# A change to a kernel

A Trainium2 kernel in raw Bass. Each change is traced through the code before it is run; then its result is given, and at the end why.

## The inputs

From the reference program:

~~~python
D_MODEL = 1024
BATCH = 1
SEQ = 2048
DEPTH = 2
DEC_BATCH = 1
DEC_SEQ = 64
PAST_LEN = 2048
CHUNK = 64
N_A_LAYERS = DEPTH // 2
N_B_LAYERS = DEPTH - N_A_LAYERS
D_RNN = D_MODEL
GATE_BLOCK = 256
N_GATE_BLOCKS = D_RNN // GATE_BLOCK
CONV_W = 4
LRU_C = 8.0
HEAD_DIM = 64
N_HEADS = D_MODEL // HEAD_DIM
N_KV = 2
GROUP = N_HEADS // N_KV
WINDOW = 128
WIN_CHUNKS = WINDOW // CHUNK
EPS = 1e-6
NEG = -1e30
kernel_name = "yoco_rglru_swa_sink_stream_step"
_drawn_inputs = setup_inputs
def setup_inputs(seed: int = 0) -> dict:
    key = jax.random.key(seed)
    ks = jax.random.split(key, 32)
    f32 = jnp.float32
    nrm = lambda k, shape, scale: jax.random.normal(k, shape, f32) * scale
    u = jax.random.uniform(ks[14], (N_A_LAYERS, D_RNN), f32, 0.9, 0.999)
    return {
        "x_prompt": nrm(ks[0], (BATCH, SEQ, D_MODEL), 1.0),
        "x_sample": nrm(ks[1], (DEC_BATCH, DEC_SEQ, D_MODEL), 1.0),
        "state_conv": nrm(ks[2], (N_A_LAYERS, DEC_BATCH, CONV_W - 1, D_RNN), 1.0),
        "state_rglru": nrm(ks[3], (N_A_LAYERS, DEC_BATCH, D_RNN), 0.5),
        "cache_k_win": nrm(ks[4], (DEC_BATCH, WINDOW, N_KV, HEAD_DIM), 1.0),
        "cache_v_win": nrm(ks[5], (DEC_BATCH, WINDOW, N_KV, HEAD_DIM), 1.0),
        "norm_a": 1.0 + nrm(ks[6], (N_A_LAYERS, D_MODEL), 0.02),
        "w_in_a": nrm(ks[7], (N_A_LAYERS, D_MODEL, 2 * D_RNN), D_MODEL ** -0.5),
        "conv_w": nrm(ks[8], (N_A_LAYERS, CONV_W, D_RNN), CONV_W ** -0.5),
        "conv_b": nrm(ks[9], (N_A_LAYERS, D_RNN), 0.02),
        "w_gate_x": nrm(ks[10], (N_A_LAYERS, N_GATE_BLOCKS, GATE_BLOCK, GATE_BLOCK), GATE_BLOCK ** -0.5),
        "b_gate_x": nrm(ks[11], (N_A_LAYERS, D_RNN), 0.02),
        "w_gate_a": nrm(ks[12], (N_A_LAYERS, N_GATE_BLOCKS, GATE_BLOCK, GATE_BLOCK), GATE_BLOCK ** -0.5),
        "b_gate_a": nrm(ks[13], (N_A_LAYERS, D_RNN), 0.02),
        "lru_lambda": jnp.log(u) - jnp.log1p(-u),
        "w_out_a": nrm(ks[15], (N_A_LAYERS, D_RNN, D_MODEL), D_RNN ** -0.5),
        "norm_kv": 1.0 + nrm(ks[16], (D_MODEL,), 0.02),
        "w_kv": nrm(ks[17], (D_MODEL, 2 * N_KV * HEAD_DIM), D_MODEL ** -0.5),
        "k_norm": 1.0 + nrm(ks[18], (HEAD_DIM,), 0.02),
        "norm_b": 1.0 + nrm(ks[19], (N_B_LAYERS, D_MODEL), 0.02),
        "w_in_b": nrm(ks[20], (N_B_LAYERS, D_MODEL, 2 * N_HEADS * HEAD_DIM), D_MODEL ** -0.5),
        "q_norm": 1.0 + nrm(ks[21], (N_B_LAYERS, HEAD_DIM), 0.02),
        "sinks": nrm(ks[22], (N_B_LAYERS, N_HEADS), 0.5),
        "w_out_b": nrm(ks[23], (N_B_LAYERS, N_HEADS * HEAD_DIM, D_MODEL), (N_HEADS * HEAD_DIM) ** -0.5),
    }
def setup_inputs(seed=0):
    import zlib
    import numpy as np
    out = dict(_drawn_inputs(seed))
    spreads = {}
    factors = {'b_gate_x': 7.186,
     'b_gate_a': 8.0,
     'norm_kv': 2.853,
     'k_norm': 2.835,
     'norm_b': 8.0,
     'q_norm': 8.0,
     'sinks': 8.0}
    for name, (base, spread) in spreads.items():
        noise = np.random.default_rng([zlib.crc32(name.encode()), seed]).standard_normal(out[name].shape)
        drawn = base * np.exp(spread * noise) if base else spread * noise
        out[name] = __import__('jax').numpy.asarray(drawn.astype(out[name].dtype))
    for name, factor in factors.items():
        out[name] = (out[name] * factor).astype(out[name].dtype)
    return out
~~~

## The kernel

This version passes the check below. Parts that the changes do not touch are left out, as marked.

~~~python
from contextlib import ExitStack
import concourse.bass as bass
from concourse import mybir
from concourse.alu_op_type import AluOpType as ALU
F32 = mybir.dt.float32
F32R = mybir.dt.float32r
ACT = mybir.ActivationFunctionType
AX = mybir.AxisListType
P = 128
D = 1024
NB = D // P
SAMPLE = 64
PROMPT = 2048
TOTAL = SAMPLE + PROMPT
WINDOW = 128
CHUNK = 64
HEAD = 64
# ... lines 18 to 20 left out
PT = 352
PN = TOTAL // PT
RT = 264
RN = TOTAL // RT
AT = 256
AN = PROMPT // AT
# ... lines 27 to 42 left out
def run_steps(eng, first, end, last, body):
# ... lines 44 to 48 left out
    for s in range(end, last):
# ... lines 50 to 54 left out
def build(nc, A):
    stack = ExitStack()
    with stack:
        def sem(name):
            return stack.enter_context(nc.semaphore(name))
# ... lines 60 to 71 left out
        ident = sb("ident", [P, P])
# ... lines 73 to 85 left out
        banks = [stack.enter_context(nc.psum_tensor(f"bank{i}", [P, 512], F32)) for i in range(4, 8)]
        s_banks = stack.enter_context(nc.psum_tensor("s_banks", [P, 4, 512], F32))
        bank = [s_banks[:, i, :] for i in range(4)] + [b[:, :] for b in banks]
# ... lines 89 to 92 left out
        w_high = sem("w_high")
        w_split = sem("w_split")
# ... lines 95 to 111 left out
        def project_memory(tag, heads):
            with ExitStack() as own:
# ... lines 114 to 116 left out
                m.banks = [bank[(0 if heads else 4) + i] for i in range(4)]
                m.sum_bank = bank[4 if heads else 0]
# ... lines 119 to 200 left out
        r.resid_done = sem("r_resid_done")
        r.x1_high = sem("r_x1_high")
        r.x1_low = sem("r_x1_low")
        r.sq_done = sem("r_sq_done")
        r.sq_added = sem("r_sq_added")
        r.kv_mm = sem("r_kv_mm")
        r.ms_done = sem("r_ms_done")
        r.std_done = sem("r_std_done")
        r.rstd_done = sem("r_rstd_done")
        r.kv_read = sem("r_kv_read")
        r.k2_done = sem("r_k2_done")
        r.kms_done = sem("r_kms_done")
        r.kstd_done = sem("r_kstd_done")
        r.krec_done = sem("r_krec_done")
        r.k_done = sem("r_k_done")
        r.v_stored = sem("r_v_stored")
        r.k_stored = sem("r_k_stored")
        r.x1_free = sem("r_x1_free")
        b1 = project_memory("b1", True)
        b1.first_weights, b1.next_units = False, 8
        b1.source, b1.dst, b1.unit, b1.gain = A["x1"], (A["qn"], A["sgb"]), U_B1, G_B
        mid.close()
        with ExitStack() as own:
            b = tensors(own)
            m = Parts()
            m.y_hi = [b(f"m_y_hi{i}", [P, NB, AT + SAMPLE], F32R) for i in range(2)]
            m.y_lo = [b(f"m_y_lo{i}", [P, NB, AT + SAMPLE], F32R) for i in range(2)]
            m.xres = b("m_xres", [P, 2, AT + SAMPLE])
            m.out = b("m_out", [P, 2, AT + SAMPLE])
            m.pt_a = b("m_pt_a", [P, 512])
            m.nmax = b("m_nmax", [P, 2, 4])
            m.nm = b("m_nm", [P, 2, 4])
            m.sm = b("m_sm", [P, 2, 4])
            m.es = b("m_es", [P, 2, 4])
            m.den = b("m_den", [P, 2, 4])
            m.dsum = b("m_dsum", [P, 2, 4])
            m.rden = b("m_rden", [P, 2, 4])
            used = (4 * NB + 4) * (AT + SAMPLE) + 512 + 7 * 8
            b("m_gap", [P, 2 * SLOTS_B * D - used])
            m.q = [b(f"m_q{i}", [P, AT // CHUNK, NB, CHUNK]) for i in range(2)]
            m.k = [b(f"m_k{i}", [P, 2, WINDOW + AT]) for i in range(2)]
            m.vt = [b(f"m_vt{i}", [P, WINDOW + AT]) for i in range(2)]
# ... lines 243 to 251 stand in the diff
        m.k_scaled = sem("m_k_scaled")
        m.s_done = sem("m_s_done")
        m.max_done = sem("m_max_done")
        m.nm_done = sem("m_nm_done")
        m.sm_done = sem("m_sm_done")
        m.exp_done = sem("m_exp_done")
        m.es_done = sem("m_es_done")
        m.dsum_done = sem("m_dsum_done")
        m.rden_done = sem("m_rden_done")
        m.p_done = sem("m_p_done")
        m.t_done = sem("m_t_done")
        m.pta_done = sem("m_pta_done")
        m.ptb_done = sem("m_ptb_done")
        m.pv_done = sem("m_pv_done")
        m.y_done = sem("m_y_done")
        m.y_high = sem("m_y_high")
        m.y_low = sem("m_y_low")
        m.vt_done = sem("m_vt_done")
        m.va_done = sem("m_va_done")
        m.vb_done = sem("m_vb_done")
        m.out_done = sem("m_out_done")
# ... lines 273 to 279 stand in the diff
        def load_input(eng, m, s, blk):
            nx = m.x.shape[1]
            need(eng, m.x_lo, NB * s + blk + 1 - nx)
            need(eng, m.sq_done, NB * s + blk + 1 - nx)
            eng.dma_start(m.x[:, blk % nx, :], m.source.rearrange("(b p) t -> p b t", p=P)[:, blk, cols(s * PT, PT)])\
               .then_inc(m.x_loaded[blk % nx], 16)
        def high_input(eng, m, s, par, blk):
            nx, n = m.x.shape[1], NB * s + blk
            eng.wait_ge(m.x_loaded[blk % nx], 16 * ((NB // nx) * s + blk // nx + 1))
            if blk == 0:
                need(eng, m.proj_done, 2 * NB * (s - 1))
            nc.scalar.activation(m.hi[par][:, blk, :], m.x[:, blk % nx, :], ACT.Copy,
                                 scale=vec[:, m.gain, blk:blk + 1]).then_inc(m.x_hi, 1)
            need(eng, m.sq_added, n)
            nc.scalar.activation(m.sq[:, 0, :], m.x[:, blk % nx, :], ACT.Square).then_inc(m.sq_done, 1)
        def low_input(eng, m, s, par, blk):
            nx, n = m.x.shape[1], NB * s + blk
            eng.wait_ge(m.x_hi, n + 1)
            nc.vector.scalar_tensor_tensor(out=m.lo[par][:, blk, :], in0=m.x[:, blk % nx, :],
                                           scalar=vec[:, m.gain, blk:blk + 1], in1=m.hi[par][:, blk, :].bitcast(F32),
                                           op0=ALU.mult, op1=ALU.subtract).then_inc(m.x_lo, 1)
            eng.wait_ge(m.sq_done, n + 1)
            if blk == 0:
                need(eng, m.ms_done, s)
                nc.vector.tensor_copy(m.acc[:, 0, :], m.sq[:, 0, :]).then_inc(m.sq_added, 1)
            else:
                eng.wait_ge(m.sq_added, n)
                nc.vector.tensor_tensor(m.acc[:, 0, :], m.acc[:, 0, :], m.sq[:, 0, :], ALU.add)\
                  .then_inc(m.sq_added, 1)
        def run_project(eng, m, body):
            if m.first_weights:
                body(0, 0)
            body(1, 1)
            with eng.Fori(0, (PN - 2) // 2) as i:
                body(i * 2 + 2, 0)
                body(i * 2 + 3, 1)
            body(PN, PN % 2)
        def project_sync(eng, m, starts):
            def body(s, par):
                for j in range(2 * NB):
                    if isinstance(s, int) and s == PN and j in starts:
                        starts[j]()
                    if known(s, 0, PN - 1) and j < NB:
# ... lines 323 to 337 left out
        def project_scalar(eng, m, after):
            def body(s, par):
# ... lines 340 to 345 left out
                for j in range(2 * NB):
# ... lines 347 to 357 left out
                    if known(s, 1, PN):
                        if m.heads and 2 <= j < NB + 2:
# ... lines 360 to 362 left out
                            nc.scalar.activation(m.qstd[:, :], bank[5 + q % 2][:, 0:PT], ACT.Sqrt,
                                                 scale=1.0 / HEAD, bias=eps[:, 0:1]).then_inc(m.qstd_done, 1)
# ... lines 365 to 375 left out
        def decays(eng):
# ... lines 377 to 385 left out
            step(nc.vector.tensor_tensor(z, e, tmp, ALU.mult))
            step(nc.vector.tensor_tensor(z2, z, z, ALU.mult))
            step(nc.vector.memset(acc, 1.0 / (2 * LW_TERMS + 1)))
            for k in range(LW_TERMS - 1, -1, -1):
                step(nc.vector.tensor_tensor(acc, acc, z2, ALU.mult))
                step(nc.vector.tensor_scalar(acc, acc, 1.0 / (2 * k + 1), None, ALU.add))
            step(nc.vector.tensor_tensor(acc, acc, z, ALU.mult))
            step(nc.vector.tensor_scalar(tmp, vec[:, LAM, :], -1.0, 0.0, ALU.mult, ALU.max))
            step(nc.vector.scalar_tensor_tensor(out=tmp, in0=acc, scalar=2.0, in1=tmp, op0=ALU.mult, op1=ALU.add))
            nc.vector.tensor_scalar(neg_decay[:, :], tmp, -4.0, None, ALU.mult)
            nc.vector.tensor_scalar(decay[:, :], tmp, 4.0, None, ALU.mult).then_inc(lw_step, 1)
        def project_vector(eng, m, after):
            def norm_head(t, q):
# ... lines 399 to 402 left out
                nc.vector.tensor_tensor(m.out[:, place(q), :], m.q[:, q % 4, :], m.qstd[:, :], ALU.mult)\
# ... lines 404 to 414 left out
            def body(s, par):
# ... lines 416 to 419 left out
                for j in range(2 * NB):
                    if known(s, 1, PN):
# ... lines 422 to 436 left out
                        nc.vector.tensor_tensor(dst, m.banks[j % 4][:, 0:PT], m.std[:, :], ALU.mult)\
# ... lines 438 to 441 left out
            def branch(s, t, j):
# ... lines 443 to 446 left out
                for w0, o, width in parts:
                    op = nc.vector.tensor_tensor(m.xb[:, q, w0 + HALO:w0 + HALO + width], m.banks[j % 4][:, o:o + width],
                                                 m.std[:, o:o + width], ALU.mult)
# ... lines 450 to 460 left out
                for tap in range(CONV):
                    if tap:
                        eng.wait_ge(m.conv_step, base + len(parts) * tap)
                    for w0, o, width in parts:
                        x = m.xb[:, q, w0 + tap:w0 + tap + width]
                        out = m.out[:, place(j), o:o + width]
                        if tap == 0:
                            op = nc.vector.tensor_scalar(out, x, vec[:, CW, j:j + 1], vec[:, CB, j:j + 1],
                                                         ALU.mult, ALU.add)
                        else:
                            op = nc.vector.scalar_tensor_tensor(out=out, in0=x, scalar=vec[:, CW + tap, j:j + 1],
                                                                in1=out, op0=ALU.mult, op1=ALU.add)
# ... lines 473 to 482 left out
        def project_tensor(eng, m, after):
            def head_sum(t, q):
                eng.wait_ge(m.q2_done, NB * t + q + 1)
                need(eng, m.qstd_done, NB * t + q - 1)
                nc.tensor.matmul(bank[5 + q % 2][:, 0:PT], head_ones[:, :], m.q2[:, q % 2, :], start=True, stop=True)\
                  .then_inc(m.qms_done, 1)
            def body(s, par):
# ... lines 490 to 492 left out
                for j in range(2 * NB):
# ... lines 494 to 496 left out
                    for n, (kt, (pw, px)) in enumerate((kt, q) for kt in range(NB) for q in three):
# ... lines 498 to 500 left out
                        mm = nc.tensor.matmul(m.banks[j % 4][:, 0:PT], w[pw][:, kt * P:(kt + 1) * P], x[:, kt, :],
                                              start=(n == 0), stop=(n == 3 * NB - 1))
                    mm.then_inc(m.proj_done, 1)
# ... lines 504 to 525 left out
        def high_part(eng, u, freed=None, count=0):
# ... lines 527 to 529 left out
            nc.scalar.activation(slot_of(u)[0], raw[:, u % 2, :], ACT.Copy).then_inc(w_high, 1)
# ... lines 531 to 587 left out
        def run_recurrent(eng, turn, last, after=None):
# ... lines 589 to 594 left out
            run_steps(eng, 2, RN - 2, last, body)
# ... lines 596 to 689 left out
        def recurrent_vector(eng):
# ... lines 691 to 695 left out
            def one_minus(s, par, g):
                n, q = NG * s + g, g % 2
                eng.wait_ge(r.a2_done, n + 1)
                nc.vector.scalar_tensor_tensor(out=r.th[:, q, :, :], in0=r.tr[:, q, :, :], scalar=1.0,
                                               in1=r.th[:, q, :, :], op0=ALU.add, op1=ALU.mult).then_inc(r.m2_done, 1)
            def gated_input(s, par, g):
                n, q = NG * s + g, g % 2
                eng.wait_ge(r.gates_read, 4 * n + 4)
                nc.vector.scalar_tensor_tensor(out=r.ti[:, q, :, :], in0=r.ti[:, q, :, :], scalar=1.0,
                                               in1=r.xc[:, g, :, :], op0=ALU.add, op1=ALU.mult).then_inc(r.ix_done, 1)
            def scan(s, par, g):
# ... lines 707 to 710 left out
                for blk in range(2):
                    c = 2 * g + blk
                    if first:
                        nc.vector.tensor_tensor_scan(r.th[:, q, blk, 0:SAMPLE], r.a[:, q, blk, 0:SAMPLE],
                                                     r.ti[:, q, blk, 0:SAMPLE], vec[:, H0, c:c + 1],
                                                     ALU.mult, ALU.add)
                        i = nc.vector.tensor_tensor_scan(r.th[:, q, blk, SAMPLE:RT], r.a[:, q, blk, SAMPLE:RT],
                                                         r.ti[:, q, blk, SAMPLE:RT], 0.0, ALU.mult, ALU.add)
                    else:
                        i = nc.vector.tensor_tensor_scan(r.th[:, q, blk, :], r.a[:, q, blk, :], r.ti[:, q, blk, :],
                                                         h_last[:, c:c + 1], ALU.mult, ALU.add)
# ... lines 722 to 731 left out
            def residual(pair, q):
# ... lines 733 to 736 left out
                nc.vector.tensor_tensor(r.x1[:, q, :], bank[4 + q][:, 0:RT], r.x1[:, q, :], ALU.add)\
# ... lines 738 to 740 left out
                nc.vector.tensor_scalar(r.x1_hi[:, q, :], r.x1[:, q, :], vec[:, G_KV, blk:blk + 1], None, ALU.mult)\
                  .then_inc(r.x1_high, 1)
                need(eng, r.sq_added, mth - 1)
                nc.vector.tensor_tensor(r.sq[:, q, :], r.x1[:, q, :], r.x1[:, q, :], ALU.mult).then_inc(r.sq_done, 1)
                eng.wait_ge(r.x1_high, mth + 1)
                nc.vector.scalar_tensor_tensor(out=r.x1_lo[:, q, :], in0=r.x1[:, q, :],
                                               scalar=vec[:, G_KV, blk:blk + 1], in1=r.x1_hi[:, q, :].bitcast(F32),
                                               op0=ALU.mult, op1=ALU.subtract).then_inc(r.x1_low, 1)
# ... lines 749 to 758 left out
            def tail_read(t):
# ... lines 760 to 765 left out
                nc.vector.tensor_tensor(r.k[:, :], bank[6][:, 0:RT], r.rstd[:, :], ALU.mult).then_inc(r.kv_read, 1)
                need(eng, r.v_stored, 16 * t)
                nc.vector.tensor_tensor(r.v[:, :], bank[7][:, 0:RT], r.rstd[:, :], ALU.mult).then_inc(r.kv_read, 1)
                eng.wait_ge(r.kv_read, 2 * t + 1)
                need(eng, r.kms_done, t)
                nc.vector.tensor_tensor(r.k2[:, :], r.k[:, :], r.k[:, :], ALU.mult).then_inc(r.k2_done, 1)
            def tail_norm(t):
# ... lines 773 to 775 left out
                nc.vector.scalar_tensor_tensor(out=r.k[:, :], in0=r.k[:, :], scalar=vec[:, KN, 0:1], in1=r.std[:, :],
                                               op0=ALU.mult, op1=ALU.mult).then_inc(r.k_done, 1)
# ... lines 778 to 812 left out
        def recurrent_scalar(eng):
# ... lines 814 to 817 left out
            def gates(s, g):
                n, q = NG * s + g, g % 2
                need(eng, r.scan_done, 2 * (n - 1))
                for mat, dst in enumerate((r.ti, r.tr)):
                    for blk in range(2):
                        c = 2 * g + blk
                        eng.wait_ge(r.gates_done, 4 * n + 2 * mat + blk + 1)
                        nc.scalar.activation(dst[:, q, blk, :], bank[2 * mat + blk][:, 0:RT], ACT.Tanh, scale=0.5,
# ... lines 826 to 838 left out
            def turn(s, par, g):
# ... lines 840 to 844 left out
                if known(s, 2, RN + 1) and g == 2:
                    eng.wait_ge(r.ms_done, t + 1)
                    need(eng, r.k_done, t)
                    nc.scalar.activation(r.std[:, :], bank[5][:, 0:RT], ACT.Sqrt, scale=1.0 / D,
                                         bias=eps[:, 0:1]).then_inc(r.std_done, 1)
                if known(s, 2, RN + 1) and g == 3:
                    eng.wait_ge(r.rstd_done, t + 1)
                    eng.wait_ge(r.kms_done, t + 1)
                    nc.scalar.activation(r.std[:, :], bank[5][:, 0:RT], ACT.Sqrt, scale=1.0 / HEAD,
# ... lines 854 to 866 left out
        def recurrent_gpsimd(eng):
# ... lines 868 to 873 left out
            def output(s, par, g):
# ... lines 875 to 877 left out
                nc.gpsimd.tensor_tensor(r.th[:, q, :, :], r.th[:, q, :, :], r.sg[:, q, :, :], ALU.mult)\
# ... lines 879 to 883 left out
            def scan_input(s, par, g):
# ... lines 885 to 887 left out
                nc.gpsimd.tensor_tensor(r.ti[:, q, :, :], r.ti[:, q, :, :], r.th[:, q, :, :], ALU.mult)\
# ... lines 889 to 908 left out
        def recurrent_tensor(eng):
            def gates(s, g):
# ... lines 911 to 914 left out
                for mat in range(2):
                    for ob in range(2):
                        need(eng, r.gates_read, 4 * (n - 1) + 2 * mat + ob + 1)
                        for i, (kt, (pw, px)) in enumerate((kt, c) for kt in range(2) for c in three):
                            at = (mat * 2 + kt) * 2 * P + ob * P
                            mm = nc.tensor.matmul(bank[2 * mat + ob][:, 0:RT], w[pw][:, at:at + P],
                                                  x[px][:, q, kt, :], start=(i == 0), stop=(i == 5))
                        mm.then_inc(r.gates_done, 1)
            def kv(t, blk):
# ... lines 924 to 928 left out
                for o in range(2):
                    w = slot(UNITS_GATE + o)
                    for i, (pw, px) in enumerate(three):
                        mm = nc.tensor.matmul(bank[6 + o][:, 0:RT], w[pw][:, blk * P:(blk + 1) * P],
                                              (r.x1_hi, r.x1_lo)[px][:, blk % 2, :],
                                              start=(blk == 0 and i == 0), stop=(blk == NB - 1 and i == 2))
                mm.then_inc(r.kv_mm, 1)
            def out(t, tp, blk):
# ... lines 937 to 946 left out
                for i, (kt, (pw, px)) in enumerate((kt, c) for kt in range(NB) for c in three):
                    mm = nc.tensor.matmul(bank[4 + blk % 2][:, 0:RT], w[pw][:, kt * P:(kt + 1) * P],
                                          (r.y_hi, r.y_lo)[px][tp][:, kt, :], start=(i == 0), stop=(i == 3 * NB - 1))
                mm.then_inc(r.out_done, 1)
            def token_sum(t):
                eng.wait_ge(r.sq_added, NB * (t + 1))
                eng.wait_ge(r.resid_done, NB * (t + 1))
                nc.tensor.matmul(bank[5][:, 0:RT], ones[:, :], r.acc[:, :], start=True, stop=True)\
                  .then_inc(r.ms_done, 1)
            def key_sum(t, last):
                eng.wait_ge(r.k2_done, t + 1)
                if not last:
                    eng.wait_ge(r.resid_done, NB * (t + 1) + 2)
                nc.tensor.matmul(bank[5][:, 0:RT], head_ones[:, :], r.k2[:, :], start=True, stop=True)\
# ... lines 961 to 994 left out
        k_src = A["k"].rearrange("(n d) t -> d n t", d=HEAD)
        k0_src = A["k0"].rearrange("(n d) t -> d n t", d=HEAD)
# ... lines 997 to 1008 left out
        def out_bank(ts, blk):
            return bank[6] if isinstance(ts, int) and ts == AN and blk % 2 else bank[7]
# ... lines 1011 to 1014 left out
        def attention_sync(eng):
            def tile(s, par, parts=range(4)):
                done = m.tile_loaded[par]
                if isinstance(s, int) and s == 0:
                    eng.dma_start(m.q[0][:, 0, :, :], q_src[:, :, 0:SAMPLE]).then_inc(done, 16)
                    for e in range(2):
                        half = m.k[0][e * HEAD:(e + 1) * HEAD, :, :]
                        eng.dma_start(half[:, :, 0:WINDOW], k0_src).then_inc(done, 16)
                        eng.dma_start(half[:, :, WINDOW:WINDOW + SAMPLE], k_src[:, :, 0:SAMPLE]).then_inc(done, 16)
                    eng.dma_start(m.vt[0][:, 0:WINDOW], A["v0"]).then_inc(done, 16)
                    eng.dma_start(m.vt[0][:, WINDOW:WINDOW + SAMPLE], A["v"][:, 0:SAMPLE]).then_inc(done, 16)
                    return
                at = (s - 1) * AT + SAMPLE
# ... lines 1028 to 1030 left out
                w0, width = (WINDOW, AT) if first else (0, WINDOW + AT)
                for part in parts:
                    if part == 0:
                        for e in range(2):
                            eng.dma_start(m.k[par][e * HEAD:(e + 1) * HEAD, :, w0:w0 + width],
                                          k_src[:, :, cols(at - WINDOW + w0, width)]).then_inc(done, 16)
                    if part == 1:
                        eng.dma_start(m.vt[par][:, w0:w0 + width], A["v"][:, cols(at - WINDOW + w0, width)])\
                           .then_inc(done, 16)
                    for j in ((), (0,), (1, 2), (3,))[part]:
                        eng.dma_start(m.q[par][:, j, :, :], q_src[:, :, cols(at + j * CHUNK, CHUNK)])\
                           .then_inc(done, 16)
            def tile_gate(s, par):
                if isinstance(s, int) and s == 0:
                    eng.dma_start(m.sg[0][:, :, 0:SAMPLE], sgb_src[:, :, 0:SAMPLE]).then_inc(m.sg_loaded[0], 16)
                else:
                    eng.dma_start(m.sg[par][:, :, :], sgb_src[:, :, cols((s - 1) * AT + SAMPLE, AT)])\
# ... lines 1048 to 1065 left out
            def load_residual(ts, blk):
                nth = NB * (ts - 1) + blk
                need(eng, m.added, nth - 1)
                eng.dma_start(m.xres[:, blk % 2, 0:AT], x1_dst[:, blk, cols((ts - 1) * AT + SAMPLE, AT)])\
# ... lines 1070 to 1077 left out
            for blk in range(NB):
                need(eng, m.added, NB * (AN - 1) + blk - 1)
                eng.dma_start(m.xres[:, blk % 2, 0:AT], x1_dst[:, blk, TOTAL - AT:TOTAL])\
                   .then_inc(m.xres_loaded[blk % 2], 16)
                eng.dma_start(m.xres[:, blk % 2, AT:AT + SAMPLE], x1_dst[:, blk, 0:SAMPLE])\
                   .then_inc(m.xres_loaded[blk % 2], 16)
            for q in range(2):
                eng.wait_ge(m.stored[q], 16 * (4 * (AN - 1) + 8))
            eng.wait_ge(misc_stored, 160)
        def run_attention(eng, body):
            for s in range(4):
                body(s, s % 2)
            with eng.Fori(0, (AN - 4) // 2) as i:
                body(i * 2 + 4, 0)
                body(i * 2 + 5, 1)
            body(AN, 0)
        def loaded(eng, s, par):
            eng.wait_ge(m.tile_loaded[par], s * 56 + (112 if par == 0 else 56))
        def valid(s, i):
            return WINDOW - CHUNK * (i // 2) if isinstance(s, int) and s == 1 and i < 4 else 0
        def attention_tensor(eng):
            def scores(s, par, i):
                u, (j, n) = unit_of(s, i), divmod(i, 2)
                if i == 0:
                    eng.wait_ge(m.k_scaled, s + 1)
                need(eng, m.exp_done, 4 * (u - 1))
                v0 = valid(s, i)
                for e in range(2):
                    rows = slice(e * HEAD, (e + 1) * HEAD)
                    for bp in range(2):
                        blk = 4 * n + 2 * bp
                        mm = nc.tensor.matmul(s_banks[:, 2 * (i % 2) + e, bp * 192 + v0:(bp + 1) * 192],
                                              m.q[par][rows, j, blk:blk + 2, :].rearrange("p b t -> p (b t)"),
                                              m.k[par][rows, n, j * CHUNK + v0:j * CHUNK + 192],
                                              start=True, stop=True, skip_group_check=True)
                mm.then_inc(m.s_done, 1)
            def transpose_p(s, par, i):
                u = unit_of(s, i)
                eng.wait_ge(m.p_done, u + 1)
                need(eng, m.pta_done, u)
                need(eng, m.ptb_done, u)
                if i == 0:
                    eng.wait_ge(m.va_done, s + 1)
# ... lines 1121 to 1128 stand in the diff
                need(eng, m.pta_done, before)
                need(eng, m.ptb_done, before)
                loaded(eng, s, par)
                if isinstance(s, int) and s == 1:
                    eng.wait_ge(m.v_zero, 1)
                pairs = 2 if isinstance(s, int) and s == 0 else 5
# ... lines 1135 to 1141 stand in the diff
                eng.wait_ge(m.pta_done, u + 1)
# ... lines 1143 to 1159 stand in the diff
                last = isinstance(ts, int) and ts == AN
                eng.wait_ge(w_split, U_OUT_B + blk + 1)
                eng.wait_ge(m.y_low, 2 + 8 * ts)
                need(eng, m.added, nth - 1 if last and blk else nth)
                w = slot_of(U_OUT_B + blk)
                for n, (kt, (pw, px)) in enumerate((kt, c) for kt in range(NB) for c in three):
                    mm = nc.tensor.matmul(out_bank(ts, blk)[:, 0:width], w[pw][:, kt * P:(kt + 1) * P],
                                          (m.y_hi, m.y_lo)[px][tp][:, kt, 0:width], start=(n == 0),
                                          stop=(n == 3 * NB - 1))
                mm.then_inc(m.out_done, 1)
            def body(s, par):
                for i in range(units(s)):
                    one, two, ob = lagged_unit(s, par, i, 1), lagged_unit(s, par, i, 2), out_block(s, i)
                    scores(s, par, i)
                    if two:
                        values(*two)
                    if one:
                        transpose_p(*one)
                    if ob:
                        output(ob[0], par if i < 2 else 1 - par, ob[1], AT)
                    if i == 0:
                        transpose_v(s, par)
            eng.wait_ge(b1.evacuated, 2 * NB * PN)
            run_attention(eng, body)
            s, par = LAST, LAST % 2
            for i in range(2):
                values(*lagged_unit(s, par, i, 2))
                if i == 0:
                    transpose_p(*lagged_unit(s, par, i, 1))
                output(s - 2, par, NB - 2 + i, AT)
            for blk in range(NB):
                output(s - 1, 1 - par, blk, AT + SAMPLE)
        def attention_vector(eng):
            def scale_keys(s, par):
                loaded(eng, s, par)
                w0, w1 = (0, WINDOW + SAMPLE) if isinstance(s, int) and s == 0 else (0, WINDOW + AT)
                if isinstance(s, int) and s == 1:
                    w0 = WINDOW
                nc.vector.tensor_scalar(m.k[par][:, :, w0:w1], m.k[par][:, :, w0:w1], kq_scale[:, 0:1], None,
                                        ALU.mult).then_inc(m.k_scaled, 1)
            def maximum(s, par, i):
                u, q, n = unit_of(s, i), i % 2, i % 2
                v0 = valid(s, i)
                if v0 and i < 2:
                    eng.wait_ge(m.t_done, u - 1)
                    nc.vector.memset(m.p[:, q, :, 0:WINDOW], 0.0).then_inc(m.p_zero, 1)
                eng.wait_ge(m.s_done, u + 1)
                pair = s_banks[:, 2 * q:2 * q + 2, 0:384].rearrange("p e (b k) -> p e b k", b=2)
                nc.vector.tensor_reduce(m.nmax[:, q, :].rearrange("p (e b) -> p e b", e=2), pair[:, :, :, v0:192],
                                        AX.X, ALU.max, negate=True).then_inc(m.max_done, 1)
                eng.wait_ge(m.max_done, u + 1)
                need(eng, m.exp_done, 4 * (u - 1))
                nc.vector.tensor_tensor(m.nm[:, q, :], m.nmax[:, q, :], neg_sink[:, 4 * n:4 * n + 4], ALU.min)\
                  .then_inc(m.nm_done, 1)
                eng.wait_ge(m.nm_done, u + 1)
                need(eng, m.es_done, u - 1)
                nc.vector.tensor_tensor(m.sm[:, q, :], m.nm[:, q, :], sink[:, 4 * n:4 * n + 4], ALU.add)\
                  .then_inc(m.sm_done, 1)
            def normalise(s, par, i):
                u, q = unit_of(s, i), i % 2
                eng.wait_ge(m.exp_done, 4 * u + 4)
                eng.wait_ge(m.es_done, u + 1)
                nc.vector.tensor_tensor(m.dsum[:, q, :], m.den[:, q, :], m.es[:, q, :], ALU.add).then_inc(m.dsum_done, 1)
# ... lines 1223 to 1240 stand in the diff
                need(eng, m.y_low, u - 1)
                eng.wait_ge(m.sg_loaded[par], s * 8 + (16 if par == 0 else 8))
                c0 = j * CHUNK
                nc.vector.tensor_tensor(m.y[:, q, :, :], bank[6][:, 0:AT].rearrange("p (b t) -> p b t", b=4),
                                        m.sg[par][:, 4 * n:4 * n + 4, c0:c0 + CHUNK], ALU.mult).then_inc(m.y_done, 1)
                eng.wait_ge(m.y_done, u + 1)
                dst = y_part(m.y_hi, s, par, i)
                nc.vector.tensor_copy(dst, m.y[:, q, :, :]).then_inc(m.y_high, 1)
            def add(ts, blk, width):
                nth, q = NB * (ts - 1) + blk, blk % 2
                eng.wait_ge(m.out_done, nth + 1)
                eng.wait_ge(m.xres_loaded[q], residual_count(ts, blk))
                each = 2 if isinstance(ts, int) and ts == AN else 1
                need(eng, m.stored[q], 16 * (4 * (ts - 1) + each * (blk // 2)))
                nc.vector.tensor_tensor(m.out[:, q, 0:width], out_bank(ts, blk)[:, 0:width], m.xres[:, q, 0:width], ALU.add)\
                  .then_inc(m.added, 1)
            def body(s, par):
                for i in range(units(s)):
                    one, two, ob = lagged_unit(s, par, i, 1), lagged_unit(s, par, i, 2), out_block(s, i)
                    maximum(s, par, i)
                    if two:
                        gate(*two)
                    if one:
                        read_pt_b(one[0], one[2])
                    normalise(s, par, i)
                    if ob:
                        add(ob[0], ob[1], AT)
                    if i == 0:
                        read_v(s, par)
                    if i == units(s) - 2 and known(s, 0, AN - 1):
                        scale_keys(s + 1, 1 - par)
            def after_project(s, j):
                if isinstance(s, int) and (s, j) == (PN, 12):
                    loaded(eng, 1, 1)
                    nc.vector.memset(m.vt[1][:, 0:WINDOW], 0.0).then_inc(m.v_zero, 1)
                    scale_keys(0, 0)
            project_vector(eng, b1, after_project)
            run_attention(eng, body)
            s, par = LAST, LAST % 2
            one = lagged_unit(s, par, 0, 1)
            gate(*lagged_unit(s, par, 0, 2))
            read_pt_b(one[0], one[2])
            add(s - 2, NB - 2, AT)
            gate(*one)
            add(s - 2, NB - 1, AT)
            for blk in range(NB):
                add(s - 1, blk, AT + SAMPLE)
        def y_part(parts, s, par, i):
            j, n = divmod(i, 2)
            if isinstance(s, int) and s == 0:
                return parts[AN % 2][:, 4 * n:4 * n + 4, AT:AT + SAMPLE]
            return parts[par][:, 4 * n:4 * n + 4, j * CHUNK:(j + 1) * CHUNK]
        def residual_count(ts, blk):
            if isinstance(ts, int) and ts == AN:
                return 16 * (4 * (AN - 1) + 2 * (blk // 2 + 1))
            return 16 * (4 * (ts - 1) + blk // 2 + 1)
        def attention_scalar(eng):
            def store(ts, blk, width):
                nth = NB * (ts - 1) + blk
                eng.wait_ge(m.added, nth + 1)
                eng.dma_start(y_dst[:, blk, cols((ts - 1) * AT + SAMPLE, AT)], m.out[:, blk % 2, 0:AT])\
                   .then_inc(m.stored[blk % 2], 16)
                if width > AT:
                    eng.dma_start(y_dst[:, blk, 0:SAMPLE], m.out[:, blk % 2, AT:width]).then_inc(m.stored[blk % 2], 16)
            def exps(s, i):
                u, q = unit_of(s, i), i % 2
                v0 = valid(s, i)
                eng.wait_ge(m.nm_done, u + 1)
                need(eng, m.t_done, u - 1)
                if v0 and i < 2:
                    eng.wait_ge(m.p_zero, i + 1)
                for e in range(2):
                    for bp in range(2):
                        k = 2 * e + bp
                        nc.scalar.activation(m.p[:, q, k, v0:192],
                                             s_banks[:, 2 * q + e, bp * 192 + v0:(bp + 1) * 192], ACT.Exp,
                                             bias=m.nm[:, q, k:k + 1], accum_out=m.den[:, q, k:k + 1])\
                          .then_inc(m.exp_done, 1)
                eng.wait_ge(m.sm_done, u + 1)
                nc.scalar.activation(m.es[:, q, :], m.sm[:, q, :], ACT.Exp).then_inc(m.es_done, 1)
            def read_pt_a(s, i):
                u = unit_of(s, i)
                eng.wait_ge(m.t_done, u + 1)
                need(eng, m.pv_done, u)
                nc.scalar.activation(m.pt_a[:, :], bank[4][:, :], ACT.Copy).then_inc(m.pta_done, 1)
            def read_v(s, par):
                n = 1 if isinstance(s, int) and s == 0 else 4
                eng.wait_ge(m.vt_done, s + 1)
# ... lines 1329 to 1335 stand in the diff
                    one = lagged_unit(s, par, i, 1)
                    exps(s, i)
                    if one:
                        read_pt_a(one[0], one[2])
                    ob = out_block(s, i)
                    if ob:
                        store(ob[0], ob[1], AT)
                    if i == 0:
                        read_v(s, par)
            run_attention(eng, body)
            s, par = LAST, LAST % 2
            one = lagged_unit(s, par, 0, 1)
            read_pt_a(one[0], one[2])
            store(s - 2, NB - 2, AT)
            store(s - 2, NB - 1, AT)
            for blk in range(NB):
                store(s - 1, blk, AT + SAMPLE)
        def attention_gpsimd(eng):
            def low(s, par, i):
                u, q = unit_of(s, i), i % 2
                eng.wait_ge(m.y_high, u + 1)
                nc.gpsimd.tensor_tensor(y_part(m.y_lo, s, par, i), m.y[:, q, :, :],
# ... lines 1358 to 1364 stand in the diff
        def _(eng):
            nc.disable_value_cache = True
            eng.dma_start(vec[:, :, :], A["vec"]).then_inc(const_loaded, 16)
            eng.dma_start(sink[:, :], A["sinks"]).then_inc(const_loaded, 16)
            eng.dma_start(halo[:, :, :], conv0).then_inc(const_loaded, 16)
            recurrent_sync(eng)
            eng.dma_start(A["k_prompt"], A["k"][:, TOTAL - WINDOW:TOTAL]).then_inc(misc_stored, 16)
            eng.dma_start(A["v_prompt"], A["v"][:, TOTAL - WINDOW:TOTAL]).then_inc(misc_stored, 16)
            eng.dma_start(A["k_sample"][:, 0:WINDOW - SAMPLE], A["k0"][:, SAMPLE:WINDOW]).then_inc(misc_stored, 16)
            eng.dma_start(A["k_sample"][:, WINDOW - SAMPLE:WINDOW], A["k"][:, 0:SAMPLE]).then_inc(misc_stored, 16)
            eng.dma_start(A["v_sample"][:, 0:WINDOW - SAMPLE], A["v0"][:, SAMPLE:WINDOW]).then_inc(misc_stored, 16)
            eng.dma_start(A["v_sample"][:, WINDOW - SAMPLE:WINDOW], A["v"][:, 0:SAMPLE]).then_inc(misc_stored, 16)
            attention_sync(eng)
            nc.disable_value_cache = False
        @block.gpsimd
        def _(eng):
            load_unit(eng, 0)
            load_unit(eng, 1)
            nc.gpsimd.memset(ident[:, :], 0.0).then_inc(const_pool, 1)
            eng.wait_ge(const_pool, 1)
            nc.gpsimd.affine_select(out=ident[:, :], in_=ident[:, :], compare_op=ALU.not_equal, fill=1.0, base=0,
                                    pattern=[[-1, P]], channel_multiplier=1).then_inc(const_pool, 1)
            recurrent_gpsimd(eng)
            low_units(eng, U_B1, UNITS)
            attention_gpsimd(eng)
        @block.scalar
        def _(eng):
            eng.wait_ge(const_loaded, 16 * N_CONST)
            nc.scalar.activation(lw[:, 0, :], vec[:, LAM, :], ACT.Abs).then_inc(lw_act, 1)
            eng.wait_ge(lw_act, 1)
            nc.scalar.activation(lw[:, 1, :], lw[:, 0, :], ACT.Exp, scale=-1.0).then_inc(lw_act, 1)
            eng.wait_ge(const_made, 3)
            recurrent_scalar(eng)
            project_scalar(eng, b1, nothing)
            attention_scalar(eng)
        @block.vector
        def _(eng):
            nc.vector.memset(eps[:, :], EPS).then_inc(const_made, 1)
            nc.vector.memset(ones[:, :], 1.0).then_inc(const_made, 1)
            nc.vector.memset(head_ones[:, :], 0.0).then_inc(const_made, 1)
            eng.wait_ge(const_made, 3)
            for e in range(2):
                nc.vector.memset(head_ones[e * HEAD:(e + 1) * HEAD, e * HEAD:(e + 1) * HEAD], 1.0)\
                  .then_inc(const_made, 1)
            eng.wait_ge(const_loaded, 16 * N_CONST)
            nc.vector.tensor_scalar(neg_sink[:, :], sink[:, :], -1.0, None, ALU.mult).then_inc(const_made, 1)
            nc.vector.tensor_scalar(kq_scale[:, :], vec[:, QN, 0:1], HEAD ** -0.5, None, ALU.mult)\
              .then_inc(const_made, 1)
            nc.vector.tensor_scalar(half_bias[:, :, :], vec[:, B_X:B_A + 1, :], 0.5, None, ALU.mult)\
# ... lines 1414 to 1422 left out
INPUTS = {"xT": (D, TOTAL), "conv0": (D, HALO), "k0": (P, WINDOW), "v0": (P, WINDOW),
          "weights": (UNITS, P, D), "vec": (P, 16, NB), "sinks": (P, 8)}
OUTPUTS = {"yT": (D, TOTAL), "conv_prompt": (D, HALO), "conv_sample": (D, HALO), "h_prompt": (P, NB),
           "h_sample": (P, NB), "k_prompt": (P, WINDOW), "v_prompt": (P, WINDOW), "k_sample": (P, WINDOW),
           "v_sample": (P, WINDOW)}
SCRATCH = {"xc": (D, TOTAL), "sga": (D, TOTAL), "x1": (D, TOTAL), "qn": (D, TOTAL), "sgb": (D, TOTAL),
           "k": (P, TOTAL), "v": (P, TOTAL)}
def layout(inputs):
# ... lines 1431 to 1448 left out
    return {
        "xT": np.ascontiguousarray(np.concatenate([g["x_sample"][0], g["x_prompt"][0]], 0).T),
        "conv0": np.ascontiguousarray(g["state_conv"][0, 0].T),
        "k0": np.ascontiguousarray(g["cache_k_win"][0].reshape(WINDOW, P).T),
        "v0": np.ascontiguousarray(g["cache_v_win"][0].reshape(WINDOW, P).T),
        "weights": np.ascontiguousarray(weights),
        "vec": np.ascontiguousarray(vec),
        "sinks": np.ascontiguousarray(np.repeat(sinks, HEAD, 0)),
# ... lines 1457 to 1463 left out
def kernel(**inputs):
# ... lines 1465 to 1477 left out
    def window(a):
        return np.ascontiguousarray(a.T).reshape(1, WINDOW, 2, HEAD)
# ... lines 1480 to 1482 left out
~~~

## The check

Each version is built for the chip and then run in the instruction-level simulator with its race detector on. The run must end, and the outputs must be finite and agree with the reference within bounds. A version can fail by a data race, a semaphore race, a deadlock, NaN or inf, wrong values, a read of memory that it has not written, or a refusal by the build. The simulator fills memory that was never written with NaN and refuses most reads of bytes that still belong to an earlier tile. The race detector takes semaphore waits and drains, with what follows from them, as order. Queue order serves between TensorE's matmuls and transposes, except in the row-tile case below; on another engine it does not order a compute instruction's write after an earlier compute instruction's read, whatever the distance. It also counts as data races, when nothing orders them, two engines on one PSUM bank and 32-partition quadrant, reads included; two matmuls from different row tiles of one tiling mode into one bank and quadrant; and two Pool instructions in which different Q7 cores both read or both write the same 16 partitions, the cores being counted from each operand's start partition. A wait on an engine's compute instruction covers its earlier compute instructions. Most reads of SBUF or PSUM bytes last written under another tensor's name are refused, padding included.

## Change 1, to the kernel above

~~~diff
--- before.py
+++ after.py
@@ -243,9 +243,10 @@
             m.v = [b(f"m_v{i}", [P, 4, P]) for i in range(2)]
             m.p = b("m_p", [P, 2, 4, 192])
             m.sg = [b(f"m_sg{i}", [P, NB, AT]) for i in range(2)]
-            m.pt_b = b("m_pt_b", [P, 512])
+            m.pt_b = b("m_pt_b", [P, 256])
             m.y = b("m_y", [P, 2, 4, CHUNK])
-            m.v_low = [b(f"m_v_low{i}", [P, 4, P]) for i in range(2)]
+            m.v_last = [b(f"m_v_last{i}", [P, 2, 4, P]) for i in range(2)]
+            m.p_last = b("m_p_last", [P, 2, 4, CHUNK])
         m.sg_loaded = sems("m_sg_loaded", 2)
         m.tile_loaded = sems("m_tile_loaded", 2)
         m.xres_loaded, m.stored = sems("m_xres_loaded", 2), sems("m_stored", 2)
@@ -273,7 +274,7 @@
         m.added = sem("m_added")
         m.p_zero = sem("m_p_zero")
         m.v_zero = sem("m_v_zero")
-        m.v_low_zero = sem("m_v_low_zero")
+        m.v_last_zero = sem("m_v_last_zero")
         three = ((0, 0), (0, 1), (1, 0))
         def nothing(s, j):
             pass
@@ -1121,8 +1122,9 @@
                     eng.wait_ge(m.vb_done, s + 1)
                 for k in range(4):
                     nc.tensor.transpose(bank[4][:, k * P:(k + 1) * P], m.p[:, i % 2, k, 0:P], ident[:, :])
-                for k in range(4):
-                    mm = nc.tensor.transpose(bank[5][:, k * P:(k + 1) * P], m.p[:, i % 2, k, CHUNK:192], ident[:, :])
+                for e in range(2):
+                    last = m.p_last[:, i % 2, 2 * e:2 * e + 2, :].rearrange("p b k -> p (b k)")
+                    mm = nc.tensor.transpose(bank[5][:, e * P:(e + 1) * P], last, ident[:, :])
                 mm.then_inc(m.t_done, 1)
             def transpose_v(s, par):
                 before = unit_of(s, 0)
@@ -1135,7 +1137,8 @@
                 for k in range(min(pairs, 4)):
                     nc.tensor.transpose(bank[4][:, k * P:(k + 1) * P], m.vt[par][:, k * CHUNK:k * CHUNK + P], ident[:, :])
                 k = pairs - 1
-                nc.tensor.transpose(bank[5][:, 0:P], m.vt[par][:, k * CHUNK:k * CHUNK + P], ident[:, :])\
+                nc.tensor.transpose(bank[5][:, 0:P], m.vt[par][:, k * CHUNK:k * CHUNK + P], ident[:, :])
+                nc.tensor.transpose(bank[5][0:HEAD, P:2 * P], m.vt[par][:, pairs * CHUNK:(pairs + 1) * CHUNK], ident[:, :])\
                   .then_inc(m.vt_done, 1)
             def values(s, par, i):
                 u, (j, n) = unit_of(s, i), divmod(i, 2)
@@ -1143,17 +1146,16 @@
                 eng.wait_ge(m.ptb_done, u + 1)
                 eng.wait_ge(m.va_done, s + 1)
                 eng.wait_ge(m.vb_done, s + 1)
-                if isinstance(s, int) and s == 0 and i == 0:
-                    eng.wait_ge(m.v_low_zero, 2)
                 need(eng, m.y_done, u)
                 for e in range(2):
                     nc.tensor.matmul(bank[6][e * HEAD:(e + 1) * HEAD, 0:AT], m.v[par][:, j, n * HEAD:(n + 1) * HEAD],
                                      m.pt_a[:, e * AT:(e + 1) * AT], start=True, stop=False, skip_group_check=True)
-                for e in range(2):
-                    mm = nc.tensor.matmul(bank[6][e * HEAD:(e + 1) * HEAD, 0:AT],
-                                          m.v_low[par][:, j, n * HEAD:(n + 1) * HEAD],
-                                          m.pt_b[:, e * AT:(e + 1) * AT], start=False, stop=True,
-                                          skip_group_check=True)
+                for bp in range(2):
+                    for e in range(2):
+                        mm = nc.tensor.matmul(bank[6][e * HEAD:(e + 1) * HEAD, bp * P:(bp + 1) * P],
+                                              m.v_last[par][:, bp, j, n * HEAD:(n + 1) * HEAD],
+                                              m.pt_b[:, e * P:(e + 1) * P], start=False, stop=True,
+                                              skip_group_check=True)
                 mm.then_inc(m.pv_done, 1)
             def output(ts, tp, blk, width):
                 nth = NB * (ts - 1) + blk
@@ -1223,18 +1225,28 @@
                 eng.wait_ge(m.dsum_done, u + 1)
                 nc.vector.reciprocal(m.rden[:, q, :], m.dsum[:, q, :]).then_inc(m.rden_done, 1)
                 eng.wait_ge(m.rden_done, u + 1)
-                for k in range(4):
-                    op = nc.vector.tensor_scalar(m.p[:, q, k, :], m.p[:, q, k, :], m.rden[:, q, k:k + 1], None, ALU.mult)
-                op.then_inc(m.p_done, 1)
+                rden = m.rden[:, q, :].unsqueeze(2)
+                nc.vector.tensor_tensor(m.p_last[:, q, :, :], m.p[:, q, :, WINDOW:192], rden.broadcast_to([P, 4, CHUNK]),
+                                        ALU.mult)
+                nc.vector.tensor_tensor(m.p[:, q, :, 0:WINDOW], m.p[:, q, :, 0:WINDOW],
+                                        rden.broadcast_to([P, 4, WINDOW]), ALU.mult).then_inc(m.p_done, 1)
             def read_pt_b(s, i):
                 u = unit_of(s, i)
                 eng.wait_ge(m.t_done, u + 1)
                 need(eng, m.pv_done, u)
-                nc.vector.tensor_copy(m.pt_b[:, :], bank[5][:, :]).then_inc(m.ptb_done, 1)
+                nc.vector.tensor_copy(m.pt_b[:, :], bank[5][:, 0:2 * P]).then_inc(m.ptb_done, 1)
             def read_v(s, par):
                 pairs = 2 if isinstance(s, int) and s == 0 else 5
                 eng.wait_ge(m.vt_done, s + 1)
-                nc.vector.tensor_copy(m.v_low[par][HEAD:P, pairs - 2, :], bank[5][HEAD:P, 0:P]).then_inc(m.vb_done, 1)
+                if isinstance(s, int) and s < 2:
+                    eng.wait_ge(m.v_last_zero, s + 1)
+                nc.vector.tensor_copy(m.v_last[par][HEAD:P, 1, pairs - 2, :], bank[5][HEAD:P, 0:P])
+                if pairs == 2:
+                    copied = nc.vector.tensor_copy(m.v_last[par][0:HEAD, 0, 0, :], bank[5][0:HEAD, P:2 * P])
+                else:
+                    copied = nc.vector.tensor_copy(m.v_last[par][0:HEAD, 0, 2:4, :],
+                                                   bank[5][0:HEAD, 0:2 * P].rearrange("p (a b) -> p a b", a=2))
+                copied.then_inc(m.vb_done, 1)
             def gate(s, par, i):
                 u, (j, n), q = unit_of(s, i), divmod(i, 2), i % 2
                 eng.wait_ge(m.pv_done, u + 1)
@@ -1329,7 +1341,10 @@
                 pairs = bank[4][:, 0:n * P].rearrange("p (a b) -> p a b", a=n)
                 copied = nc.scalar.activation(m.v[par][:, 0:n, :], pairs, ACT.Copy)
                 if n > 1:
-                    copied = nc.scalar.activation(m.v_low[par][HEAD:P, 0:n - 1, :], pairs[HEAD:P, 1:n, :], ACT.Copy)
+                    if isinstance(s, int) and s < 2:
+                        eng.wait_ge(m.v_last_zero, s + 1)
+                    nc.scalar.activation(m.v_last[par][HEAD:P, 1, 0:3, :], pairs[HEAD:P, 1:4, :], ACT.Copy)
+                    copied = nc.scalar.activation(m.v_last[par][0:HEAD, 0, 0:2, :], pairs[0:HEAD, 2:4, :], ACT.Copy)
                 copied.then_inc(m.va_done, 1)
             def body(s, par):
                 for i in range(units(s)):
@@ -1358,7 +1373,7 @@
                                         y_part(m.y_hi, s, par, i).bitcast(F32), ALU.subtract).then_inc(m.y_low, 1)
             eng.wait_ge(b1.evacuated, 2 * NB * PN)
             for i in range(2):
-                nc.gpsimd.memset(m.v_low[i][0:HEAD, :, :], 0.0).then_inc(m.v_low_zero, 1)
+                nc.gpsimd.memset(m.v_last[i][:, :, :, :], 0.0).then_inc(m.v_last_zero, 1)
             run_attention(eng, lambda s, par: [low(s, par, i) for i in range(units(s))])
         block = stack.enter_context(nc.Block())
         @block.sync
~~~

### Trace

1. The hunks, in order.
- Allocation: `m.pt_b` shrinks to [128, 256]; `m.v_low[i]` [128, 4, 128] becomes `m.v_last[i]` [128, 2, 4, 128]; new `m.p_last` [128, 2, 4, 64].
- `m.v_low_zero` is renamed `m.v_last_zero`.
- `transpose_p`: two transposes of `p_last` into `bank[5][:, 0:256]` replace four.
- `transpose_v`: an added transpose into `bank[5][0:HEAD, P:2 * P]` now carries `vt_done`.
- `values`: the `v_low_zero` wait goes; four matmuls of 128 columns into `bank[6]` replace two of 256.
- `normalise`: two `tensor_tensor` ops, the first writing `p_last`, the second `p[..., 0:WINDOW]` with `p_done`.
- `read_pt_b` copies 256 columns.
- Vector `read_v`: a `v_last_zero` wait for s < 2, two copies into `v_last`.
- Scalar `read_v`: the same wait under `n > 1`, two copies into `v_last`.
- GpSimd zeroes all of `v_last[i]`.

2. Space and names. Per partition: `pt_b` −1024 B, `v_last` +2 × 2048 B, `p_last` +2048 B, net +5120 B. The total cannot be formed, since the allocation lines are left out. First writers under the new names: `v_last` is wholly written by the memset; `p_last[:, q]` by `normalise` before `transpose_p` passes `eng.wait_ge(m.p_done, u + 1)`; `pt_b` wholly by `read_pt_b`. The memset still stands behind `eng.wait_ge(b1.evacuated, 2 * NB * PN)`. What earlier tensors occupied these addresses is in lines left out.

3. Layout of the last key chunk. `p[:, q, k]` has k = 2e + bp, partitions (b, t), since the query operand is `"p b t -> p (b t)"`. `last` is [128, (bp, key)], so its transpose in `bank[5][:, e*P:(e+1)*P]` has partitions (bp, key) and columns (b, t). In `values` the matmul (bp, e) contracts `v_last[:, bp, j, n*64:(n+1)*64]` with `pt_b[:, e*128:(e+1)*128]`, K = 128, into rows e*64.., columns bp*128... `pt_a[:, e*256:(e+1)*256]` holds k = 2e, 2e+1, so columns bp*128.. belong to bp in both. Slot bp = 0 must hold V chunk j+2 on partitions 0–63 with zeros above; slot bp = 1 the same chunk on 64–127 with zeros below.

4. Does `v_last` get those chunks? Pair k holds chunk k on partitions 0–63 and chunk k+1 on 64–127.
- pairs = 5, scalar: `[HEAD:P, 1, 0:3]` from upper halves of pairs 1–3 is chunks 2, 3, 4 for j = 0, 1, 2. `[0:HEAD, 0, 0:2]` from lower halves of pairs 2, 3 is chunks 2, 3.
- pairs = 5, vector: `[HEAD:P, 1, 3]` from the upper half of pair 4 is chunk 5. `[0:HEAD, 0, 2:4]` takes columns 0:128 (lower half of pair 4, chunk 4) and 128:256 (new transpose of `vt[:, 320:384]`, chunk 5). Column 384 equals `WINDOW + AT`, in bounds.
- pairs = 2: upper half of pair 1 is chunk 2 into `[HEAD:P, 1, 0]`; `vt[:, 128:192]`, loaded by the sample DMA, goes to `[0:HEAD, 0, 0]`.
All eight slots match j+2, and no copy touches the zero halves. For s = 1, `valid` gives v0 ≤ 128, so `p[..., 128:192]` is always written by the exps.

5. The new transpose: input [128, 64], output 64 partitions × 128 fp32 columns from partition 0, identity [128, 128]. It contracts over 128 rows like its neighbour, so no second row tile enters `bank[5]`. The vector copies read only `[HEAD:P, 0:P]` and `[0:HEAD, 0:2P]`, all written; `[HEAD:P, P:2P]` is not read there. `vt_done` on the last transpose covers the earlier ones by TensorE order.

6. Accumulation in `bank[6]`. The e = 0 start clears quadrants 0–1 and writes columns 0:256; e = 1 does so on quadrants 2–3. The Trainium skill, "PSUM — Partial Sum Buffer", says the clear covers the bank on the written quadrants only, and a later matmul without the first flag adds where bits are set. All four new matmuls land on set bits and add. Each of the (e, bp) regions gets exactly one `stop=True` matmul. The stop flag changes no bits.

7. Does `normalise` overwrite `p_last[:, q]` while unit u−2 is still being transposed? `normalise(u)` waits `exp_done ≥ 4u + 4`; `exps(u)` waited `need(eng, m.t_done, u - 1)`, the transposes of units 0..u−2. For u = 2: `t_done ≥ 1`, unit 0, slot 0. For u = 10: `t_done ≥ 9`, unit 8. The chain closes it. `p_done` sits on the second op and a wait on it covers the first. The two ops touch disjoint bytes of `p` (128:192 read, 0:128 rewritten) and both follow `eng.wait_ge(m.rden_done, u + 1)`.

8. A new hazard: the first op now reads `p[:, q, :, 128:192]` without rewriting it, and `exps(u+2)` writes it. `exps(u+2)` waits `t_done ≥ u + 1`, and `transpose_p(u)` waited `p_done ≥ u + 1`. Ordered. `rden` for u+2 is rewritten after `dsum_done`, downstream of the same chain. Both SBUF inputs start at partition 0, and the broadcast steps only along the free dims.

9. The removed `v_low_zero` wait. Before, TensorE waited for both memsets at s = 0. Now vector `read_v(0)` waits `v_last_zero ≥ 1`, the memset of `v_last[0]`, then raises `vb_done` to 1, which `values` waits for. For s = 1 vector and scalar each wait ≥ 2 before writing `v_last[1]`, and `values` waits `va_done`, `vb_done ≥ 2`. Scalar first writes `v_last[0]` at s = 2, after its own wait of ≥ 2 at s = 1. Could ≥ 1 be met by the other increment? Both come from the GpSimd queue; an instruction completes when all eight cores finish their share, and each core works in FIFO order, so count 1 is memset 0. The two memsets write different tensors, each core on its own 16 partitions.

10. Rewriting `v_last[par]` at s against `values` of s−2. Both `read_v` wait `vt_done ≥ s + 1`. The last `values` of s−2 (lag two units) is issued in body s−1, before `transpose_v(s)` on TensorE, so that wait covers it. For s = 2 the two units of s = 0 finish at i = 0, 1 of s = 1. Scalar and vector write different j slots of `v_last`.

11. `bank[4]` and `bank[5]` sharing. Scalar reads only `bank[4]`, vector only `bank[5]`. `transpose_v` waits `pta_done`, `ptb_done ≥ before`. The next `transpose_p` with unit i = 0 waits `va_done` and `vb_done ≥ s + 1`, and both now sit on the last copy of their engine, one increment per tile for pairs = 2 and 5 alike. `read_pt_b` keeps `need(eng, m.pv_done, u)` before rewriting `pt_b`. No new wait depends on a later instruction: `v_last_zero` depends only on earlier GpSimd work and `b1.evacuated`.

12. Weighing. Indices, accumulation bits and semaphore counts agree, and no fault follows from the printed lines. The riskiest new access is the matmul read of the zero halves of `v_last` after the direct wait was dropped; it is closed by `eng.wait_ge(m.v_last_zero, s + 1)` in vector `read_v` together with `eng.wait_ge(m.vb_done, s + 1)` in `values`. The 5120 B of growth is the item that cannot be summed. The forecast is a pass.

Verdict before the run: it passes the check (chance of passing: 77 in 100).

### Result

The version passed the check. It also gave the right result on a Trainium2 chip.

## Why change 1 passed

A near version failed with a data race:

~~~text
RaceCondition: Serialization hazard (Pool instruction with Q7 core 4 writing SBUF partitions 64-79 then Pool instruction with Q7 core 0 writing SBUF partitions 64-79): the earlier instruction is Pool instruction #239 and engine Pool is only synchronized with Pool instructions through #236 when the current instruction issues; two Q7 cores both reading, or both writing, the same 16 SBUF partitions at the same time can corrupt data and hang the Pool engine (seen on trn2 hardware). Make the Pool engine wait for the earlier instruction's completion before it issues the current one.
Earlier instruction:
[cut]
~~~

From that version to this one:

~~~diff
--- before.py
+++ after.py
@@ -1147,6 +1147,4 @@
                 eng.wait_ge(m.va_done, s + 1)
                 eng.wait_ge(m.vb_done, s + 1)
-                if isinstance(s, int) and s == 0 and i == 0:
-                    eng.wait_ge(m.v_last_zero, 4)
                 need(eng, m.y_done, u)
                 for e in range(2):
@@ -1241,4 +1239,6 @@
                 pairs = 2 if isinstance(s, int) and s == 0 else 5
                 eng.wait_ge(m.vt_done, s + 1)
+                if isinstance(s, int) and s < 2:
+                    eng.wait_ge(m.v_last_zero, s + 1)
                 nc.vector.tensor_copy(m.v_last[par][HEAD:P, 1, pairs - 2, :], bank[5][HEAD:P, 0:P])
                 if pairs == 2:
@@ -1342,4 +1342,6 @@
                 copied = nc.scalar.activation(m.v[par][:, 0:n, :], pairs, ACT.Copy)
                 if n > 1:
+                    if isinstance(s, int) and s < 2:
+                        eng.wait_ge(m.v_last_zero, s + 1)
                     nc.scalar.activation(m.v_last[par][HEAD:P, 1, 0:3, :], pairs[HEAD:P, 1:4, :], ACT.Copy)
                     copied = nc.scalar.activation(m.v_last[par][0:HEAD, 0, 0:2, :], pairs[0:HEAD, 2:4, :], ACT.Copy)
@@ -1372,6 +1374,5 @@
             eng.wait_ge(b1.evacuated, 2 * NB * PN)
             for i in range(2):
-                nc.gpsimd.memset(m.v_last[i][0:HEAD, 1, :, :], 0.0).then_inc(m.v_last_zero, 1)
-                nc.gpsimd.memset(m.v_last[i][HEAD:P, 0, :, :], 0.0).then_inc(m.v_last_zero, 1)
+                nc.gpsimd.memset(m.v_last[i][:, :, :, :], 0.0).then_inc(m.v_last_zero, 1)
             run_attention(eng, lambda s, par: [low(s, par, i) for i in range(units(s))])
         block = stack.enter_context(nc.Block())
~~~

The most fragile place is the GpSimd zeroing of `m.v_last`. The near version zeroed only the unused halves, one with `memset(m.v_last[i][HEAD:P, 0, :, :], 0.0)`, which starts at partition 64. The check and the message count Q7 cores from the operand's start partition, so core 0 writes partitions 64-79 there.

The earlier instruction, #239, wrote those partitions from core 4, so it started at partition 0 and spanned at least 80 partitions. It is likely a write in `low_units`, which is not printed. Pool was synchronized only through #236. The message's rule: two different cores may not write the same 16 partitions unordered.

`memset(m.v_last[i][:, :, :, :], 0.0)` starts at partition 0, so core 4 keeps 64-79. The old `m.v_low[i][0:HEAD, :, :]` memset was safe the same way.

The full memset also covers bytes that the copies fill. Hence `eng.wait_ge(m.v_last_zero, s + 1)` in both `read_v`.

The near version on a chip: not run.

The trace in hindsight. Step 10 closes with a false sentence: scalar and vector do not keep to different j slots, since both write j = 2, scalar in `[HEAD:P, 1, 0:3]` and vector in `[0:HEAD, 0, 2:4]`. Those bytes are disjoint, so its conclusion stands. Step 9 decided it: the `v_last_zero` waits order the memsets before the copies, and "each core on its own 16 partitions" is the property that the near version lost. Step 9 applied it only between the two memsets. It never tested the preceding Pool work in `low_units` or named the start at partition 0 as the guard, and step 12 ranked the zero-half read as riskiest instead. Steps 7, 8, 10 and 11 rested on `need`, `unit_of`, `units` or `lagged_unit`, which are left out. The result settles step 2's doubts: the 5120 B growth fits, and no read under an earlier tensor's name was refused.

To carry over. When a change adds or reshapes a GpSimd write, check its start partition against the unsynchronized Pool instructions before it, since a start at 64 after a write from partition 0 that reaches past partition 63 puts two cores on the same 16 partitions. When a memset is widened to start at 0, check that every copy into the newly covered bytes waits for it.
